# A change to a kernel

A Trainium2 kernel in raw Bass. Each change is traced through the code before it is run; then its result is given, and at the end why.

## The inputs

From the reference program:

~~~python
D_MODEL = 1024
BATCH = 1
SEQ = 256
DEPTH = 2
GRID_W = 64
CTX_LEN = 256
HEAD_DIM = 64
BLOCK = 128
WINDOW = 128
ROPE_BASE = 10000.0
NORM_EPS = 1e-6
NEG_INF = -1e30
N_BRANCH = 4
BRANCH_WIDTH = 256
RW_HEADS = 4
RW_WIDTH = RW_HEADS * HEAD_DIM
RW_DECAY_LORA = 64
RW_AAA_LORA = 64
RW_MV_LORA = 32
RW_GATE_LORA = 128
RW_GN_EPS = 64e-5
SW_HEADS = 4
SW_KV_HEADS = 2
MLA_HEADS = 4
MLA_NOPE = 64
MLA_ROPE = 32
MLA_V = 64
MLA_Q_RANK = 256
MLA_KV_RANK = 128
GA_HEADS = 4
GA_KV_HEADS = 2
D_FF = 3584
N_EXPERTS = 8
TOP_K = 2
D_FF_EXPERT = 3584
MOE_BLOCK = 128
IN_WIDTHS = (4 * RW_WIDTH,
             SW_HEADS * HEAD_DIM, SW_KV_HEADS * HEAD_DIM, SW_KV_HEADS * HEAD_DIM,
             MLA_Q_RANK, MLA_KV_RANK, MLA_ROPE,
             GA_HEADS * HEAD_DIM, GA_KV_HEADS * HEAD_DIM, GA_KV_HEADS * HEAD_DIM,
             N_BRANCH * D_MODEL)
kernel_name = 'hybrid_flow_backbone'
~~~

The reference program's inputs, by name, type and shape:

~~~text
x: float32 [1, 256, 1024]
c: float32 [1, 1024]
ctx: float32 [1, 256, 1024]
c_ctx: float32 [1024]
w_mod: float32 [2, 1024, 6144]
b_mod: float32 [2, 6144]
norm1: float32 [2, 1024]
norm2: float32 [2, 1024]
w_in: float32 [2, 1024, 6560]
w_branch: float32 [2, 4, 256, 1024]
w_out: float32 [2, 1024, 1024]
rw_mu: float32 [2, 2, 1024]
rw_w0: float32 [2, 2, 256]
rw_w1: float32 [2, 2, 256, 64]
rw_w2: float32 [2, 2, 64, 256]
rw_a0: float32 [2, 2, 256]
rw_a1: float32 [2, 2, 256, 64]
rw_a2: float32 [2, 2, 64, 256]
rw_v0: float32 [1, 256]
rw_v1: float32 [1, 256, 32]
rw_v2: float32 [1, 32, 256]
rw_g1: float32 [2, 256, 128]
rw_g2: float32 [2, 128, 256]
rw_k_k: float32 [2, 256]
rw_k_a: float32 [2, 256]
rw_r_k: float32 [2, 256]
rw_ln_w: float32 [2, 256]
rw_ln_b: float32 [2, 256]
sw_sink: float32 [2, 4]
mla_q_norm: float32 [2, 256]
mla_w_uq: float32 [2, 256, 384]
mla_kv_norm: float32 [2, 128]
mla_w_ukv: float32 [2, 128, 512]
ga_q_norm: float32 [2, 64]
ga_k_norm: float32 [2, 64]
ffn_w1: float32 [1, 1024, 3584]
ffn_w3: float32 [1, 1024, 3584]
ffn_w2: float32 [1, 3584, 1024]
moe_router: float32 [1, 1024, 8]
moe_w1: float32 [1, 8, 1024, 3584]
moe_w3: float32 [1, 8, 1024, 3584]
moe_w2: float32 [1, 8, 3584, 1024]
final_norm: float32 [1024]
~~~

## The kernel

This version passes the check below. Parts that the changes do not touch are left out, as marked.

~~~python
import numpy as np
import concourse.bass as bass
from concourse import mybir
from contextlib import ExitStack
P = 128
D = 1024
KD = D // P
CTX = 256
LAT = 256
TOK = CTX + LAT
DEPTH = 2
# ... lines 12 to 18 stand in the diff
CH = 128
NCH = TOK // CH
HD = 64
EXPERTS = 8
FF = 3584
FT = FF // P
# ... lines 25 to 31 stand in the diff
BIG_PLACES = (1, 2)
PLACE_OF_PASS = (3, 1, 4, 2, 5, 6, 7)
LARGEST = BIG_PASSES[0]
LAST_TURN = 2
AGAIN = 5
PASSES = EXPERTS + AGAIN
MOD_UNITS = 6 * D // UC
NEG = -1e30
F32 = mybir.dt.float32
I32 = mybir.dt.int32
F32R = mybir.dt.float32r
VEC = {}
_n = 0
for _name, _w in (("c", 8), ("cc", 8), ("b_mod", 96), ("norm1", 16), ("norm2", 16), ("final", 8), ("mu", 32),
                  ("w0", 8), ("a0", 8), ("v0", 2), ("k_k", 4), ("k_a", 4), ("r_k", 4), ("ln_w", 4), ("ln_b", 4),
                  ("mla_q", 4), ("mla_kv", 2), ("ga_q", 2), ("ga_k", 2), ("sink", 8), ("eps", 1), ("eps_kk", 1),
                  ("eps_gn", 1)):
    VEC[_name] = _n
    _n += _w
NVEC = _n
SM = {}
_n = 0
for _name, _w in (("w1", 256), ("a1", 256), ("g1", 256), ("v1", 64), ("w2", 256), ("a2", 256), ("g2", 256),
                  ("v2", 256), ("uq", 768), ("ukv", 512)):
    SM[_name] = _n
    _n += _w
NSM = _n
CN = {}
_n = 0
for _name, _w in (("ones", 128), ("sel", 4), ("ident", 128), ("heads", 128), ("rot64", 128), ("rot96", 128), ("tri", 128),
                  ("cos64", 256), ("sin64", 256), ("cos96", 256), ("sin96", 256), ("band", 512),
                  ("strict0", 128), ("strict1", 128), ("incl0", 128), ("incl1", 128),
                  ("near0", 64), ("near1", 64), ("far0", 64), ("far1", 64), ("eye64", 64), ("iota", 256), ("lane8", 8), ("sel8", 8), ("place", 7), ("fold", MORE)):
    CN[_name] = _n
    _n += _w
NCN = _n
FIRST_CN = CN["heads"]
PROJ_UNITS, MERGE_UNITS, OUT_UNITS = 10, 20, 4
MIXER_UNITS = PROJ_UNITS + MERGE_UNITS + OUT_UNITS
FFN_IN_UNITS, FFN_OUT_UNITS = 2 * PAIRS, FT // 2
NORM_MOD_COUNT = 5
EARLY_RING = 4
DENSE_UNITS = EARLY_RING + 2 * (MOD_UNITS - 2 * D // UC) + 2 * D // UC - NORM_MOD_COUNT + 2 * MIXER_UNITS + FFN_IN_UNITS + FFN_OUT_UNITS
EARLY_MODS = 2 * D // UC
EARLY_ORDER = [m for pair in range(EARLY_MODS // 2) for m in (pair, EARLY_MODS // 2 + pair)]
NORM_MODS = ([(1, EARLY_MODS + n) for n in range(3)], [(1, EARLY_MODS + 3 + n) for n in range(2)])
NORM_MOD_TILES = ((0, 4, 16), (30, 34))
assert NORM_MOD_COUNT == sum(len(mods) for mods in NORM_MODS)
ATTENTION_MODS = ([(0, m) for m in range(EARLY_MODS, MOD_UNITS)] + [(1, m) for m in range(EARLY_MODS)],
                  [(1, m) for m in range(EARLY_MODS + NORM_MOD_COUNT, MOD_UNITS)])
ATTENTION_IN = [EARLY_RING + PROJ_UNITS]
ATTENTION_IN.append(ATTENTION_IN[0] + len(ATTENTION_MODS[0]) + MERGE_UNITS + OUT_UNITS + FFN_IN_UNITS + FFN_OUT_UNITS
                    + PROJ_UNITS)
MOD_AT = {(0, m): n for n, m in enumerate(EARLY_ORDER[:EARLY_RING])}
for _at, _mods in zip(ATTENTION_IN, ATTENTION_MODS):
    MOD_AT.update({lm: _at + n for n, lm in enumerate(_mods)})
LAYER_UNITS = tuple([at - PROJ_UNITS + u for u in range(PROJ_UNITS)] + [at + len(mods) + u for u in range(rest)]
                    for at, mods, rest in zip(ATTENTION_IN, ATTENTION_MODS,
                                              (MERGE_UNITS + OUT_UNITS + FFN_IN_UNITS + FFN_OUT_UNITS,
                                               MERGE_UNITS + OUT_UNITS)))
assert LAYER_UNITS[1][-1] == DENSE_UNITS - 1
HALVES = [(u, b) for units in LAYER_UNITS for u in units for b in range(2)]
LAYER_END = (2 * len(LAYER_UNITS[0]), len(HALVES))
LAYER_START = (0, LAYER_END[0])
ATT_AT, GATE_AT = 8, 2 * PROJ_UNITS
OUT_AT = GATE_AT + 2 * MERGE_UNITS
FFN_AT = 2 * MIXER_UNITS
DOWN_AT = FFN_AT + 2 * FFN_IN_UNITS
NORM_MOD_AT = DENSE_UNITS + EXPERTS * MOE_UNITS
EARLY_AT = NORM_MOD_AT + NORM_MOD_COUNT
ALL_UNITS = EARLY_AT + EARLY_MODS - EARLY_RING
assert MOE_UNITS % AGAIN_RING == 0 and MOE_UNITS % AHEAD == 0 and AHEAD <= AGAIN_RING <= MOE_RING
NT = 44
R_, K_, V_, Z_ = 8, 10, 12, 14
KK_, G_, KS_, TMP_ = 0, 2, 4, 6
TH_, AH_, GH_, VH_ = 16, 17, 18, 19
LW_, Q_, A_, KDIR_ = 20, 22, 24, 26
HATS_ = 28
Y_, VT_ = 18, 14
BK_, E0_, E1_, D8_, FG_, M_, AR2_ = 6, 20, 21, 23, 24, 36, 40
# ... lines 112 to 120 left out
NSQ, NR = {"n1": 16, "n2": 30, "final": 30}, {"n1": 24, "n2": 38, "final": 38}
# ... lines 122 to 147 left out
def backbone(nc, wstream, small, vecs, consts, router, xin, out, known):
# ... lines 149 to 151 left out
    with ctx:
# ... lines 153 to 157 left out
        spare_units = sb("spare_units", [P, 2, UW])
        ring = sb("ring", [P, RING, UW])
        high_at = nc.sbuf_base
        ring_at = high_at - 4 * RING * UW
# ... lines 162 to 166 left out
        arena = sb("arena", [P, NT, TOK])
# ... lines 168 to 194 left out
        unit_loaded = [sem(f"unit_loaded{i}") for i in range(RING)]
        moe_loaded = [sem(f"moe_loaded{i}") for i in range(MOE_RING)]
# ... lines 197 to 202 left out
        products = sem("products")
        vectors = sem("vectors")
# ... lines 205 to 208 left out
        def done(*step):
            name, value = book.known.get(step, ("products", 1))
            return by_name[name], value
        def T(i, n=1):
            return arena[:, i, :] if n == 1 else arena[:, i:i + n, :]
# ... lines 214 to 217 left out
        def S(name, at=0, n=128):
# ... lines 219 to 251 left out
            return lat if l == DEPTH - 1 else lat + [(0, CTX), (P, CTX)]
        def pairs_of(l):
            return [(br, q, nk, i, hs) for br in range(3) for q, nk in q_blocks(l) for i, hs in enumerate(((0, 3), (1, 2)))]
        def steps_of(l):
            return len(pairs_of(l)) + 3
        def mods_at(l, n):
            twice = max(0, len(ATTENTION_MODS[l]) - len(pairs_of(l)))
            return range(2 * n, 2 * n + 2) if n < twice else range(n + twice, n + twice + 1) if n + twice < len(ATTENTION_MODS[l]) else ()
        def weights_due(l, n):
            return GATE_AT + 2 * (n - len(pairs_of(l)) + 2)
        def gate_tiles_of(l, n):
            per, first = (1, 12) if l == 0 else (2, 8)
            return range(max(0, per * (n - first)), max(0, min(KD, per * (n - first + 1))))
        rope_jobs = [("qc", 0), ("qc", 1), ("qc", 2), ("qc", 3), ("kpe", 0), ("gaq", 0), ("gaq", 1), ("gak", 0),
                     ("swk", 0), ("swq", 0), ("swq", 1)]
        rope_tile = {"swq": SWQ, "swk": SWK, "gaq": GAQ, "gak": GAK, "qc": QC, "kpe": KPE}
        norm_jobs = [("mla_q", [CQ, CQ + 1], 256), ("mla_kv", [CKV], 128), ("ga_q", [GAQ], HD), ("ga_q", [GAQ + 1], HD),
                     ("ga_k", [GAK], HD)]
        norm_bank = (6, 7, 4, 5, 6)
        def lo(l):
            return 0 if l < DEPTH - 1 else CTX
        def key_only(l, name):
            return 0 if name in ("swk", "gak", "kpe", "ga_k", "mla_kv") else lo(l)
        def token_blocks(cols):
            return list(enumerate(range(cols.start, cols.stop, P)))
        def acc_tokens(t):
            return Shifted(acc[:, t, :])
        def attention_products(l):
            q, a = slice(lo(l), TOK), slice(0, TOK)
            return [(CQ, P, q), (CQ + 1, P, q), (CKV, P, a), (KPE, 96, a), (GAQ, P, q), (GAQ + 1, P, q),
                    (GAK, P, a), (SWK, P, a), (SWQ, P, q), (SWQ + 1, P, q)]
        spread = T(KDIR_ + 1).rearrange("p (c n) -> p c n", c=NCH)
        router_w = sb("router_w", [P, KD, 32])
        router_shift = sb("router_shift", [P, KD, EXPERTS])
        shift_logit = sb("shift_logit", [P, EXPERTS])
        logit, pick1, pick2 = sb("logit", [P, 2, 8]), sb("pick1", [P, 2, 8]), sb("pick2", [P, 2, 8])
        picked = sb("picked", [P, 2, 8])
        scan8, gate8, rank8 = sb("scan8", [P, 2, 8]), sb("gate8", [P, 2, 8]), sb("rank8", [P, 2, 8])
        top = sb("top", [P, 2, 2])
        topd = sb("topd", [P, 2])
        pass_rank, pass_gate = sb("pass_rank", [P, 2, PASSES + 1]), sb("pass_gate", [P, 2, PASSES + 1])
        ftm = T(0, 4).rearrange("p a b -> p (a b)").rearrange("p (t d) -> p t d", t=2)
        acc = T(4, 4).rearrange("p a b -> p (a b)").rearrange("p (k t) -> p k t", k=KD)
        def part(name, shape, at):
            return nc.alloc_sbuf_tensor_at(name, shape, F32R, offset=at)
        def tile_at(i):
            return arena_at + 4 * TOK * i
        wh = part("weights_high", [P, 4, HALF], high_at)
        ring_low = part("weights_low", [P, RING, UW], ring_at)
        more = T(25, 12).rearrange("p a b -> p (a b)").rearrange("p (s w) -> p s w", s=3)
        more_low = part("more_weights_low", [P, 3, UW], tile_at(25))
        past_layers, past_tables = vfirst_at, (cn_at + 4 * CN["sin64"] + 127) // 128 * 128
        assert past_tables + 4 * UW <= cn_at + 4 * CN["iota"]
        layers_at = past_layers + 4 * (2 * TOK + NSM - UW)
        layers_unit = nc.alloc_sbuf_tensor_at("layers_unit", [P, UW], F32, offset=layers_at)
        layers_low = part("layers_low", [P, UW], layers_at)
        tables_unit = nc.alloc_sbuf_tensor_at("tables_unit", [P, UW], F32, offset=past_tables)
        spare_low = part("spare_low", [P, 2, UW], spare_at)
        tables_low = part("tables_low", [P, UW], past_tables)
        def split_tiles(name, i, n=KD):
            return part(name, [P, n, TOK], tile_at(i))
        h_low = part("h_low", [P, KD, TOK], hT_at)
        h_parts = {"rwkv": (split_tiles("h_high_rwkv", 28), split_tiles("h_low_rwkv", 36)),
                   "attention": (split_tiles("h_high_attention", 28), split_tiles("h_low_attention", 36)),
                   "gates": (split_tiles("h_high_gates", 8), h_low),
                   "ffn": (split_tiles("h_high_ffn", 30), h_low)}
        y_high = (split_tiles("y_high0", 16, 4), split_tiles("y_high1", 40, 4))
        y_low = split_tiles("y_low", 0)
        m_high, m_low = split_tiles("m_high", 8), split_tiles("m_low", MT)
        hid_high, hid_low = split_tiles("hid_high", 38, 4), split_tiles("hid_low", 0, FT)
        def norm_mod_room(t):
            return T(t, 4).rearrange("p a b -> p (a b)")
        def early_room(i):
            return norm_mod_room(4 * i)
        def early_banks(n):
            return 4 + n % 2, 6 + n % 2
        def norm_mods(part_):
            return list(enumerate(NORM_MODS[part_])), ((5, 6, 7), (1, 2))[part_]
        def slot_memory(s):
            if s < EARLY_SLOTS:
# ... lines 332 to 337 stand in the diff
            return slot_memory((MOE_UNITS * i + q) % MOE_RING if isinstance(i, int) else q % AGAIN_RING)
        def unit_landed(i, q):
            if isinstance(i, int):
# ... lines 341 to 350 stand in the diff
        xh = part("tokens_high", [P, KD, SLOTS], tile_at(8))
        xl = part("tokens_low", [P, KD, SLOTS], tile_at(10))
        gh = part("hidden_high", [P, FT, SLOTS], tile_at(14))
        xs = nc.alloc_sbuf_tensor_at("tokens", [P, KD, SMALL], F32, offset=tile_at(8))
        gs = nc.alloc_sbuf_tensor_at("hidden", [P, FT, SMALL], F32, offset=tile_at(14))
        gl = part("hidden_low", [P, FT, SLOTS], hT_at)
        def order_room(name, shape, at, dt=F32):
            return nc.alloc_sbuf_tensor_at(name, shape, dt, offset=hT_at + 4 * (FT * SLOTS + at))
        over_f = order_room("over_f", [P, PASSES + 2], 0)
        over_i = order_room("over_i", [P, PASSES + 2], 16, I32)
        shift_of = order_room("shift_of", [P, AGAIN + 1], 32)
        count8, place8, room8, more8, until8, since8, left8 = (
            order_room(f"{name}8", [P, EXPERTS], 40 + EXPERTS * n)
            for n, name in enumerate(("count", "place", "room", "more", "until", "since", "left")))
        over8 = order_room("over8", [P, EXPERTS, EXPERTS], 96)
        chosen = order_room("chosen", [P, PASSES, EXPERTS], 160)
        chosen_of = order_room("chosen_of", [P, PASSES, EXPERTS], 272)
        halves_of = (T(10)[0:SMALL, :], T(11)[0:SMALL, :])
        gact = T(12).rearrange("p (a f) -> p a f", a=2)
        ghid = T(13).rearrange("p (a f) -> p a f", a=2)
        ys = part("y_rows_high", [P, D], tile_at(21))
        yl = part("y_rows_low", [P, D], tile_at(41))
        slot_gate = rs[:, 0:1]
        pm = T(23).rearrange("p (g t s) -> p g t s", g=2, t=2)
        ptg = part("slot_rows", [P, LAT], tile_at(24))
        gh2 = nc.alloc_sbuf_tensor_at("more_hidden", [P, FT, MORE], F32, offset=past_layers)
        gact2 = nc.alloc_sbuf_tensor_at("more_gact", [P, 2, 2, MORE], F32, offset=past_layers + 4 * FT * MORE)
        ptg2 = part("more_slot_rows", [P, LAT], past_layers + 4 * (FT + 4) * MORE)
        x2 = nc.alloc_sbuf_tensor_at("more_tokens", [P, KD, MORE], F32, offset=past_layers + 4 * ((FT + 4) * MORE + LAT))
        assert past_layers + 4 * ((FT + 4 + KD) * MORE + LAT) <= layers_at
        halves2 = nc.alloc_sbuf_tensor_at("more_halves", [P, 2, 2 * UC], F32, offset=state_at)
        ys2 = part("more_rows_high", [P, D // 2], hT_at)
        yl2 = part("more_rows_low", [P, D // 2], hT_at + 4 * (D // 2))
        slot_gate2 = rs[:, 1:2]
        pm2 = T(ROWS).rearrange("p (g t s) -> p g t s", g=2, t=2)
        more_products, more_scalars, more_vectors = sem("more_products"), sem("more_scalars"), sem("more_vectors")
        by_name.update({s.name: s for s in (more_products, more_scalars, more_vectors)})
        e_products, e_scalars, e_vectors = sem("e_products"), sem("e_scalars"), sem("e_vectors")
        moe_used = sem("moe_used")
        half_out, half_added = sem("half_out"), sem("half_added")
        by_name.update({s.name: s for s in (e_products, e_scalars, e_vectors, moe_used)})
        def per_pass(s):
            return MOE_UNITS if s is moe_used else book.known.get(("pass", s.name), 1)
        def in_pass(i, *step):
            name, value = book.known.get(step, ("e_products", 1))
            s = by_name[name]
            return s, (i + 1) * per_pass(s) + value
        BOUNDARY = [(name, b) for name in ("y kept", "gathered kept", "gathered low") for b in range(2)] + \
            [(name, q) for name in ("next high", "next low") for q in range(AHEAD - (name == "next low"))]
        def more_bank(p):
            return bank[6 + p % 2 if p else 4]
        def is_small(i):
            return not isinstance(i, int) or i not in BIG_PASSES
        def small_turn(i):
            return PAIRS * (i - (sum(b < i for b in BIG_PASSES) if isinstance(i, int) else len(BIG_PASSES)))
        def pass_end(s, kind):
            mark = ("pass", s.name)
            assert book.known_next.get(mark, book.reached(s)) == book.reached(s), (mark, kind)
            book.known_next[mark] = book.reached(s)
            for step in BOUNDARY:
                name, value = book.marks.get((kind, *step), (None, 0))
                if name == s.name:
                    assert book.known_next.get(step, (name, value)) == (name, value), (step, kind)
                    book.known_next[step] = (name, value)
        block = ctx.enter_context(nc.Block())
        @block.sync
        def _(sp):
            sp.dma_start(vec[:], vecs).then_inc(vec_loaded, 16)
            for k in (0, KD // 2):
                sp.dma_start(xT[:, k:k + KD // 2, :], xin[:, k:k + KD // 2, :]).then_inc(x_loaded, 16)
            for u in range(RING):
                sp.dma_start(ring[:, u, :], wstream[u]).then_inc(unit_loaded[u], 16)
            scratch = {units[0] + u: l for l, units in enumerate(LAYER_UNITS) for u in (5, 6, 7)}
            assert all(u % RING for u in scratch)
            norm_mods_at = {LAYER_UNITS[0][OUT_AT // 2] + RING: (0, done("branch product", 0, 31)),
                            LAYER_UNITS[0][DOWN_AT // 2] + RING: (1, done("w3", 0, FT - 1))}
            early_slots = {DENSE_UNITS - 3 * EARLY_SLOTS + 3 * s: s for s in range(EARLY_SLOTS)}
            for u in range(RING, DENSE_UNITS):
                if u in norm_mods_at:
                    part_, room_free = norm_mods_at[u]
                    sp.wait_ge(*room_free)
                    for i, t in enumerate(NORM_MOD_TILES[part_]):
                        sp.dma_start(norm_mod_room(t), wstream[NORM_MOD_AT + part_ * len(NORM_MODS[0]) + i])\
                            .then_inc(norm_mods_loaded, 16)
                if u in early_slots:
                    s = early_slots[u]
                    sp.wait_ge(*done("branch product", 1, 3))
                    sp.dma_start(moe_slot(0, s)[0], wstream[DENSE_UNITS + s]).then_inc(moe_loaded[s], 16)
                sp.wait_ge(unit_used, u - RING + 1)
                if u in scratch:
                    sp.wait_ge(*done("hats", scratch[u], 1, 1))
                sp.dma_start(ring[:, u % RING, :], wstream[u]).then_inc(unit_loaded[u % RING], 16)
                if u == RING:
                    for i in range(EARLY_MODS - EARLY_RING):
                        sp.dma_start(early_room(i), wstream[EARLY_AT + i]).then_inc(early_mod_loaded[i], 16)
                if u == RING + 1:
                    sp.dma_start(cn[:, FIRST_CN:NCN], consts[:, FIRST_CN:NCN]).then_inc(const_loaded, 16)
# ... lines 448 to 454 stand in the diff
                sp.dma_start(moe_slot(0, s)[0], wstream[DENSE_UNITS + s]).then_inc(moe_loaded[s], 16)
            def first_unit(i):
                e = sp.value_load(over_i[0:1, bass.ds(i + 1, 1)], min_val=0, max_val=EXPERTS - 1)
                return sp.snap(e * MOE_UNITS + DENSE_UNITS)
            for i in range(EXPERTS):
                if i == 1:
                    sp.wait_ge(*done("over"))
                first = first_unit(i) if i else DENSE_UNITS
                for q in range(0 if i else MOE_RING, MOE_UNITS):
                    sp.wait_ge(moe_used, (i + 1) * MOE_UNITS + q - MOE_RING + 1)
                    sp.dma_start(moe_slot(i, q)[0], wstream[first + q]).then_inc(unit_landed(i, q)[0], 16)
            sp.wait_ge(*done("over again"))
            again = sp.value_load(over_i[0:1, 0:1], min_val=0, max_val=AGAIN)
            with sp.If(again > 0):
                sp.wait_ge(moe_used, (EXPERTS + 1) * MOE_UNITS)
                with sp.Fori(0, again) as j:
                    first = first_unit(j + EXPERTS)
                    for q in range(MOE_UNITS):
                        sp.wait_ge(moe_used, j * MOE_UNITS + ((EXPERTS + 1) * MOE_UNITS + q - AGAIN_RING + 1))
                        sp.dma_start(moe_slot(j, q)[0], wstream[first + q]).then_inc(again_loaded[q % AGAIN_RING], 16)
            for k in (0, KD // 2):
                sp.wait_ge(*done("final", k + KD // 2 - 1))
                sp.dma_start(out[:, k:k + KD // 2, :], hT[:, k:k + KD // 2, CTX:TOK]).then_inc(out_stored, 16)
            sp.wait_ge(out_stored, 32)
        @block.tensor
        def _(pe):
            def mm(o, lhsT, rhs, first=True, last=True):
                return nc.tensor.matmul(o, lhsT, rhs, start=first, stop=last)
            def unread(n, b, width=LAT):
                for _ in range(n):
                    mm(bank[b][:, 0:width], C("ones"), C("cos64", width) if width == LAT else C("ones", width))
            def three(o, left, right, first, last):
                mm(o, left[0], right[0], first, False)
                mm(o, left[0], right[1], False, False)
                return mm(o, left[1], right[0], False, last)
            half = [0]
            def next_half():
                j = half[0]
                half[0] += 1
                u, cols = half_at(j)
                pe.wait_ge(*done("weights low", j))
                return j, wh[:, j % 4, :], ring_low[:, u % RING, cols]
            def half_done(ins, j, *step):
                u, _ = half_at(j)
                ins.then_inc(*tick(unit_used if j % 2 else products, *step))
                book.same(step, ("used", j))
            def project(o, w, stage, l, cols, width=P):
                high, low = h_parts[stage]
                for k in range(KD):
                    pe.wait_ge(*done("h low", stage, l, k))
                    left = (w[0][:, k * P:k * P + width], w[1][:, k * P:k * P + width])
                    ins = three(o, left, (high[:, k, cols], low[:, k, cols]), k == 0, k == KD - 1)
                return ins
            def mod_row(l, m, b):
                u = MOD_AT[l, m]
                pe.wait_ge(unit_loaded[u % RING], 16 * (u // RING + 1))
                mod_row_of(ring[:, u % RING, :], b).then_inc(*tick(unit_used, "mod row product", l, m))
            def norm_mod_row(part_, i):
                (l, m), b = NORM_MODS[part_][i], norm_mods(part_)[1][i]
                pe.wait_ge(norm_mods_loaded, 16 * (len(NORM_MODS[0]) * (1 + part_) - part_))
                mod_row_of(norm_mod_room(NORM_MOD_TILES[part_][i]), b).then_inc(*tick(products, "mod row product", l, m))
            def norm_mod_turns(part_):
                for i, (l, m) in norm_mods(part_)[0]:
                    mod_turn(l, m, i, norm_mods(part_)[1][i])
            def mod_row_of(w, b):
                for k in range(KD):
                    for c in range(2):
                        g = 2 * (k % 2) + c
                        at = k * UC + c * P
                        ins = mm(bank[b][32 * g:32 * g + 32, 0:P], csil[:, k, :], w[:, at:at + P], k < 2, k >= KD - 2)
                return ins
            def mod_turn(l, m, half, b):
                pe.wait_ge(*done("mod row", l, m))
                mm(bank[b][:, UC:UC + 4], T(ROWS)[:, half * P:(half + 1) * P], C("sel", 4))\
                    .then_inc(*tick(products, "mod product", l, m))
            def early_row(n):
                m, b = EARLY_ORDER[n], early_banks(n)[0]
                if n < EARLY_RING:
                    mod_row(0, m, b)
                else:
# ... lines 535 to 572 left out
            def spread_root(tag, cols, b):
                pe.wait_ge(*done("diagonal", tag))
                mm(bank[b][:, cols], C("ones"), T(NR[tag[0]])[:, cols]).then_inc(*tick(products, "root spread", tag))
# ... lines 576 to 649 left out
            def kk_spread(l):
                pe.wait_ge(*done("kk scale", l))
                pe.wait_ge(*done("spread", l))
                for j in range(2):
                    for c in range(NCH):
                        ins = mm(bank[4 + j][:, c * CH:(c + 1) * CH], spread[:, c, :], T(KDIR_)[:, j * CH:(j + 1) * CH])
                    ins.then_inc(*tick(products, "kk spread", l, j))
# ... lines 657 to 892 left out
            def attention_in(l):
# ... lines 894 to 912 left out
                def norm_sum(n):
                    name, tiles, width = norm_jobs[n]
                    cols = slice(key_only(l, name), TOK)
                    pe.wait_ge(*(done("y root", l, n) if n < 2 else done("k taken", l, n - 2)))
# ... lines 917 to 921 left out
                def q_up(h):
                    pe.wait_ge(*(done("branch a", l, h) if h < 2 else done("prep root", l, h - 2)))
# ... lines 924 to 938 left out
                def rotate(n):
# ... lines 940 to 942 left out
                    elif name in ("gaq", "gak"):
# ... lines 944 to 948 left out
                    else:
                        pe.wait_ge(*(done("prep root", l, n + 1) if n else done("k taken", l, 3)))
# ... lines 951 to 955 left out
                def values(b):
# ... lines 957 to 970 left out
                    elif b == 3:
# ... lines 972 to 1011 left out
            def attention(l):
                pairs, mods = pairs_of(l), ATTENTION_MODS[l]
                def scores(n):
                    br, q, nk, _, hs = pairs[n]
                    if n == 0:
# ... lines 1017 to 1019 left out
                        pe.wait_ge(*done("kpe spread", l, 3))
# ... lines 1021 to 1097 left out
            def merge(l):
# ... lines 1099 to 1151 left out
                mean_square_of_sum(("n2", l), cols, 4)
# ... lines 1153 to 1159 left out
                spread_root(("n2", l), cols, 4)
# ... lines 1161 to 1287 left out
            def expert_pass(i, wide_next=False):
# ... lines 1289 to 1304 left out
                def by_unit(q, factors, low_done, beside=None):
                    low = moe_slot(i, q)[1]
                    high = moe_high(q)
                    pe.wait_ge(*(here("high", q) if q >= AHEAD else before("next high", q)))
# ... lines 1309 to 1319 left out
                def more_ahead(q):
# ... lines 1321 to 1325 left out
                    elif q < MOE_UNITS - 2:
# ... lines 1327 to 1352 left out
                for p in range(PAIRS):
                    for b in range(2):
# ... lines 1355 to 1364 left out
                        if wide:
                            by_unit(q, [(bank[3 + p % 2][:], (xh[:, 4 * b + k, :], xl[:, 4 * b + k, :]),
                                         slice(k * TOK, (k + 1) * TOK), b == 0 and k == 0, b == 1 and k == 3)
                                        for k in range(4)],
                                    here("low", q) if q >= AHEAD - 1 else before("next low", q),
# ... lines 1370 to 1402 left out
                for b in range(2):
                    if b == 0:
                        pe.wait_ge(*here("gates kept"))
                    elif wide:
# ... lines 1407 to 1472 left out
        def _(act):
# ... lines 1474 to 1478 left out
            def root(o, i, scale, eps, *step):
# ... lines 1480 to 1482 left out
            def rms_root(tag, cols, b):
                act.wait_ge(*done("mean square", tag))
                n = len(token_blocks(cols))
                root(token_root[:, 0:n], bank[b][:, 0:2 * n].rearrange("p (t c) -> p t c", c=2)[:, :, 0], 1.0 / D,
                     V("eps"), "root", tag)
            def squares(tag, cols, after, b=0, first_weights=None, begin=KD):
                f(nm[:, 3:4], V("eps"), ACT.Sqrt)
                for k in range(KD):
                    act.wait_ge(*done("residual", *after, k))
                    square(tag, k, cols)
                    if tag[0] == "n2" and k < KD // 2:
# ... lines 1494 to 1496 left out
                if tag == ("n2", 1):
# ... lines 1498 to 1526 left out
            def weights_high(upto):
                while split[0] < upto:
# ... lines 1529 to 1531 left out
                    act.wait_ge(unit_loaded[u % RING], 16 * (u // RING + 1))
                    if j >= 4:
                        act.wait_ge(*done("used", j - 4))
                    f(wh[:, j % 4, :], ring[:, u % RING, cols], ACT.Copy).then_inc(*tick(scalars, "weights high", j))
# ... lines 1536 to 1576 left out
            for l in range(DEPTH):
# ... lines 1578 to 1613 left out
                def second_exps(j, part_):
# ... lines 1615 to 1619 left out
                    elif part_ == 1:
# ... lines 1621 to 1631 left out
                for i, t in enumerate(IN_ORDER):
# ... lines 1633 to 1645 left out
                    if i == 4:
                        act.wait_ge(*done("kk sum", l))
                        root(T(KDIR_)[:, 0:2 * CH], bank[4][:, 0:2 * CH], 1.0, V("eps_kk"), "kk root", l)
                        f(T(KDIR_ + 1).rearrange("p (g n) -> p g n", n=HD),
                          C("ident").rearrange("p (g n) -> p g n", n=16)[:, :, 0:1].to_broadcast([P, 2 * NCH, HD]),
                          ACT.Copy).then_inc(*tick(scalars, "spread", l))
# ... lines 1652 to 1729 left out
                for j in range(2):
                    act.wait_ge(*done("y var", l, j))
                    root(T(Q_ + j)[:, cols], bank[6 + j][:, cols], 1.0 / HD, V("eps_gn"), "y root", l, j)
# ... lines 1733 to 1751 left out
                def norm_root(n):
# ... lines 1753 to 1755 left out
                    root(T(SQ[n])[:, ncols], bank[norm_bank[n]][:, ncols], 1.0 / width, V("eps"), "prep root", l, n)
# ... lines 1757 to 1783 left out
                for h in range(4):
                    act.wait_ge(*done("roped", l, 4))
                    f(T(KC + h)[HD:96, :], T(KPE)[HD:96, :], ACT.Copy).then_inc(*tick(scalars, "kpe spread", l, h))
# ... lines 1787 to 1860 left out
                squares(("n2", l), cols, (l, 1), 4, at + FFN_AT, KD if l else KD // 2)
# ... lines 1862 to 1892 left out
            def expert_pass(i, wide_next=False):
# ... lines 1894 to 1905 left out
                def high(q):
                    if not wide or not AHEAD <= q < MOE_UNITS:
# ... lines 1908 to 1910 left out
                    act.wait_ge(*here("spent", q - AHEAD))
                    f(moe_high(q), moe_slot(i, q)[0], ACT.Copy).then_inc(*tick(e_scalars, kind, "high", q))
                def next_high(q):
# ... lines 1914 to 1917 left out
                    if wide:
                        act.wait_ge(*here("spent", MOE_UNITS + q - AHEAD))
# ... lines 1920 to 1949 left out
                for p in range(PAIRS):
                    if full:
                        more_half(p)
                    high(2 * p + AHEAD)
# ... lines 1954 to 1963 left out
                    high(2 * p + AHEAD + 1)
# ... lines 1965 to 1985 left out
                for q in range(2 * PAIRS + AHEAD, MOE_UNITS):
                    high(q)
                    if q == 2 * PAIRS + AHEAD + LAST_TURN:
                        keep_hidden(PAIRS - 1)
                for q in range(AHEAD):
                    if q == AHEAD - 1:
# ... lines 1992 to 1999 left out
                act.wait_ge(*(here("next high", AHEAD - 1) if wide_next else here("y high", 1)))
# ... lines 2001 to 2019 left out
        def _(dve):
# ... lines 2021 to 2041 left out
            def diagonal(tag, cols):
                n = len(token_blocks(cols))
                dve.wait_ge(*done("root", tag))
# ... lines 2045 to 2092 left out
            def first_scale():
# ... lines 2094 to 2103 left out
                dve.wait_ge(*done("root spread", tag))
# ... lines 2105 to 2130 left out
            def scale_x(tag, cols, l=None, stage=None, beside=None, between=None):
                if tag == ("n2", 1):
# ... lines 2133 to 2138 left out
                if tag == ("n2", 1):
                    logits()
                    pick_largest(0)
                scale = bank[{"n1": 3, "n2": 4}[tag[0]]]
                dve.wait_ge(*done("root spread", tag))
                for k in range(KD + 3 if stage else KD):
# ... lines 2145 to 2148 left out
                    if tag == ("n2", 1):
# ... lines 2150 to 2155 left out
            def weights_low(upto):
                while split[0] < upto:
# ... lines 2158 to 2161 left out
                    step(vx.tensor_tensor(ring_low[:, u % RING, cols], ring[:, u % RING, cols],
                                          wh[:, j % 4, :].bitcast(F32), ALU.subtract), "weights low", j)
# ... lines 2164 to 2175 left out
            def features(l):
                at = LAYER_START[l]
                weights_low(at + 4)
                for i, t in enumerate(IN_ORDER):
# ... lines 2180 to 2194 left out
                    if i == 4:
                        dve.wait_ge(*done("kk root", l))
# ... lines 2197 to 2200 left out
                    if i == 5:
                        own()
                        for j in range(2):
                            dve.wait_ge(*done("kk spread", l, j))
# ... lines 2205 to 2359 left out
            def solve(l, n):
# ... lines 2361 to 2367 left out
                elif n < 4:
# ... lines 2369 to 2381 left out
                elif n < 4:
                    second_hats(l, n - 2)
                elif n >= 6:
# ... lines 2385 to 2402 left out
            def head_norm(l):
# ... lines 2404 to 2413 left out
                for j in range(2):
                    dve.wait_ge(*done("y root", l, j))
# ... lines 2416 to 2426 left out
            def attention_prep(l):
                at, lat = LAYER_START[l] + ATT_AT, slice(CTX, TOK)
                def norm(n):
                    name, tiles, width = norm_jobs[n]
                    cols = slice(key_only(l, name), TOK)
                    dve.wait_ge(*done("prep root", l, n))
# ... lines 2433 to 2529 left out
            def merge(l):
# ... lines 2531 to 2561 left out
                for t in range(KD):
# ... lines 2563 to 2573 left out
                    if t >= 2:
                        add_square(("n2", l), t - 1, cols)
# ... lines 2576 to 2580 left out
            for l in range(DEPTH):
# ... lines 2582 to 2598 left out
                scale_x(("n2", l), slice(lo(l), TOK), l, None if l else "ffn")
# ... lines 2600 to 2738 left out
            def expert_pass(i, wide_next=False):
# ... lines 2740 to 2749 left out
                def low(q):
                    if not wide or not AHEAD <= q < MOE_UNITS:
# ... lines 2752 to 2789 left out
                if wide:
                    dve.wait_ge(*before("next high", AHEAD - 1))
                    if full:
                        dve.wait_ge(*done("more spent", AHEAD - 1))
                    rest(i, AHEAD - 1).then_inc(*tick(e_vectors, kind, "low", AHEAD - 1))
                else:
                    book.leave_out(e_vectors)
                for p in range(PAIRS):
                    low(2 * p + AHEAD)
# ... lines 2799 to 2808 left out
                    low(2 * p + AHEAD + 1)
# ... lines 2810 to 2838 left out
                for q in range(2 * PAIRS + AHEAD, MOE_UNITS):
                    low(q)
                    if q == 2 * PAIRS + AHEAD + LAST_TURN:
                        hidden_low(PAIRS - 1)
                for q in range(AHEAD - 1):
# ... lines 2844 to 2877 left out
            dve.wait_ge(*done("root spread", ("final",)))
# ... lines 2879 to 2882 left out
def layouts(x, ctx, c, c_ctx, w_mod, b_mod, norm1, norm2, w_in, w_branch, w_out, rw_mu, rw_w0, rw_w1, rw_w2,
# ... lines 2884 to 2886 left out
    stream = np.zeros((ALL_UNITS, P, UW), np.float32)
# ... lines 2888 to 2945 left out
    e = stream[n:NORM_MOD_AT].reshape(EXPERTS, MOE_UNITS, P, UW)
# ... lines 2947 to 3058 left out
~~~

## The check

Each version is built for the chip and then run in the instruction-level simulator with its race detector on. The run must end, and the outputs must be finite and agree with the reference within bounds. A version can fail by a data race, a semaphore race, a deadlock, NaN or inf, wrong values, a read of memory that it has not written, or a refusal by the build. The simulator fills memory that was never written with NaN and refuses most reads of bytes that still belong to an earlier tile. The race detector takes semaphore waits and drains, with what follows from them, as order. Queue order serves between TensorE's matmuls and transposes, except in the row-tile case below; on another engine it does not order a compute instruction's write after an earlier compute instruction's read, whatever the distance. It also counts as data races, when nothing orders them, two engines on one PSUM bank and 32-partition quadrant, reads included; two matmuls from different row tiles of one tiling mode into one bank and quadrant; and two Pool instructions in which different Q7 cores both read or both write the same 16 partitions, the cores being counted from each operand's start partition. A wait on an engine's compute instruction covers its earlier compute instructions. Most reads of SBUF or PSUM bytes last written under another tensor's name are refused, padding included.

## Change 1, to the kernel above

~~~diff
--- before.py
+++ after.py
@@ -12,7 +12,7 @@
 UW = 2048
 UC = UW // KD
 RING = 4
-MOE_RING = 11
+MOE_RING = 12
 AGAIN_RING = 7
 EARLY_SLOTS = 4
 HALF = UW // 2
@@ -25,7 +25,7 @@
 PAIRS = FF // UC
 SLOTS = 128
 MOE_UNITS = 3 * PAIRS
-AHEAD = 3
+AHEAD = 2
 SMALL = SLOTS // 2
 MORE = SLOTS // 4
 BIG_PASSES = (2, 4)
@@ -332,6 +332,8 @@
                 return ((spare_units[:, 0, :], spare_low[:, 0, :]), (spare_units[:, 1, :], spare_low[:, 1, :]),
                         (layers_unit[:, :], layers_low[:, :]), (tables_unit[:, :], tables_low[:, :]))[s]
             s -= EARLY_SLOTS
+            if s == RING + 3:
+                return last_unit, last_low[:, :]
             r = (DENSE_UNITS + s) % RING
             return (ring[:, r, :], ring_low[:, r, :]) if s < RING else (more[:, s - RING, :], more_low[:, s - RING, :])
         def moe_slot(i, q):
@@ -341,10 +343,11 @@
                 n = MOE_UNITS * i + q
                 return moe_loaded[n % MOE_RING], 16 * (n // MOE_RING + 1)
             return again_loaded[q % AGAIN_RING], (i - EXPERTS) * (16 * MOE_UNITS // AGAIN_RING) + 16 * (q // AGAIN_RING + 1)
-        more_high = part("more_weights_high", [P, UW], tile_at(37))
+        last_unit = T(37, 4).rearrange("p a b -> p (a b)")
+        last_low = part("last_weights_low", [P, UW], tile_at(37))
         def moe_high(q):
             a = q % AHEAD
-            return more_high[:, :] if a == 2 else wh[:, 2 * a:2 * a + 2, :].rearrange("p a w -> p (a w)")
+            return wh[:, 2 * a:2 * a + 2, :].rearrange("p a w -> p (a w)")
         def half_at(j):
             u, b = HALVES[j]
             return u, slice(b * HALF, (b + 1) * HALF)
@@ -448,7 +451,9 @@
                     sp.dma_start(sm[:], small[0]).then_inc(small_loaded, 16)
                     sp.dma_start(router_w[:], router).then_inc(router_loaded, 16)
             for s in range(EARLY_SLOTS, MOE_RING):
-                if s < EARLY_SLOTS + RING:
+                if s == MOE_RING - 1:
+                    sp.wait_ge(*done("root spread", ("n2", 1)))
+                elif s < EARLY_SLOTS + RING:
                     sp.wait_ge(unit_used, DENSE_UNITS - RING + 1 + s - EARLY_SLOTS)
                 else:
                     sp.wait_ge(*done("root", ("n2", 1)))
~~~

### Trace

**Step 1. The diff by hunk.**
- `MOE_RING` 11 → 12: length of `moe_loaded`, slot index modulo, SP waits on `moe_used`.
- `AHEAD` 3 → 2: `moe_high` buffers, `BOUNDARY`, the `high`/`low` schedules on ACT, DVE and PE.
- `slot_memory`: index `RING + 3` after subtraction returns `last_unit`, `last_low`.
- `more_high` goes; `last_unit` (arena tiles 37 to 40) and `last_low` (same bytes) arrive.
- `moe_high`: only the halves of `wh`.
- SP prologue: `s == MOE_RING - 1` waits for `done("root spread", ("n2", 1))`.

**Step 2. Constants.** UC = 2048/8 = 256, PAIRS = 3584/256 = 14, MOE_UNITS = 42. The assert needs 42 % 7 = 0, 42 % 2 = 0 and 2 <= 7 <= 12. All hold.

**Step 3. Slot map and sizes.** Slots 0 to 3 are the early ones. Slots 4 to 7 give s = 0 to 3, in `ring`. Slots 8 to 10 give s = 4 to 6, so `more[:, 0..2, :]`, tiles 25 to 36. Slot 11 gives s = 7 = RING + 3, caught by the new test before `more[:, 3, :]` could be indexed. A tile is 512 × 4 = 2048 bytes; `T(37, 4)` flattens to 2048 floats, [P, UW], and `last_low` starts at `tile_at(37)` with the same 8192 bytes. `yl` starts at tile 41, so it does not overlap. No arena growth occurs. `last_unit` is assigned before the Block, where the printed calls to `moe_slot` run, so the closure finds the name.

**Step 4. Ring counts on SP.** For i = 0 the loop starts at q = 12 and waits for `moe_used` >= 42 + 12 - 12 + 1 = 43: unit 0 is spent, and slot 12 % 12 = 0 is its slot. For i = 1, q = 0, n = 42, slot 6; the wait is 84 + 0 - 11 = 73 = 42 + 31, so units 0 to 30 are spent, and unit 30 is the last holder of slot 6. For i = 7, q = 41, n = 335, slot 11; the wait is 336 + 41 - 11 = 366 = 42 + 324, covering unit 323, which is 323 % 12 = 11. `unit_landed` gives 16 × (335 // 12 + 1) = 448 on `moe_loaded[11]`, which receives its 28 loads. The same index and divisor are used on both sides, and a semaphore's next load waits for use of the last one. No two in-flight loads share a semaphore, the DMA hazard that the Trainium skill's DMA page warns of.

**Step 5. Again passes.** `moe_slot` takes q % 7, slots 0 to 6, and never slot 11. SP first waits for `moe_used` >= 9 × 42, so all 336 ordinary units are spent whatever the ring length was. The again counts do not use `MOE_RING`.

**Step 6. Are tiles 37 to 40 free when slot 11 is first filled?** Earlier uses named in print are `h_high_ffn` and norm-mod room (through tile 37), `hid_high` (38 to 41), `y_high1` (40 to 43), the n2 squares from `NSQ["n2"] = 30`, and `NR["n2"] = 38`. Tile 38 is the dangerous one: `spread_root` reads `T(NR[tag[0]])[:, cols]` on PE after DVE's diagonal. A wait on `root` alone would let the DMA overwrite it. The new branch waits instead for `tick(products, "root spread", tag)`, put on that very matmul. The spread waits for `diagonal` on DVE, and `diagonal` waits for `root` on ACT. Their earlier instructions are therefore ordered too: squares, merge reads of `y_high1`, and layer 0 work. The spread's own increment covers earlier PE reads.

**Step 7. After that point, before the passes.** Named buffers of the MoE phase are `ftm` 0 to 3, `acc` 4 to 7, tokens 8 to 11, `gact`/`ghid` 12 and 13, hidden 14 to 20, rows 21 and 22, `pm` 23, `ptg` 24 and `yl` 41 and 42. None is in 37 to 40. `pm2 = T(ROWS)` cannot be located, since the value of `ROWS` is left out; it was live beside `more_high` in the passing code's wide pass. Bodies of `scale_x` are left out in part and not guessed at.

**Step 8. Can the new SP wait stall?** At s = 11 SP has already issued slots 0 to 10 and all dense units. The n2 spread depends on PE, ACT and DVE work fed by those units, not on slot 11. SP had already waited for `root` of the same tag, directly before. The wait adds no cycle.

**Step 9. The two high buffers.** `moe_high(0)` is `wh[:, 0:2, :]`, `moe_high(1)` is `wh[:, 2:4, :]`; each is 2 × 1024 = 2048 columns. ACT's `high(q)` waits for `here("spent", q - AHEAD)`: unit 2 for unit 0, unit 17 for unit 15, unit 41 for unit 39, always the prior holder by parity. `next_high` after a wide pass waits for 40 + q: units 40 and 41. PE reads unit 0 and 1 after `before("next high", q)`, units from 2 after `here("high", q)`. No buffer is overwritten unread.

**Step 10. Low parts.** `BOUNDARY` holds next high 0 and 1, next low 0. DVE makes the first low part in the former pass (`range(AHEAD - 1)`), then `rest(i, 1)` after `before("next high", 1)`. PE takes low 0 from before and low 1 from here: `q >= AHEAD - 1`. Units 2 to 29 come from the pair loop (2p + 2 and 2p + 3), 30 to 41 from the tail. There is no gap or repetition.

**Step 11. A cycle with one fewer unit ahead?** In trip p, `high(2p + 2)` waits for unit 2p and `high(2p + 3)` for unit 2p + 1; PE needs neither of these highs to finish those units, whose highs came in trip p - 1. In the tail the last turn is at q = 28 + 2 + 2 = 32, after `high` has waited for unit 30; the old value was 33, again waiting for 30. The hidden part of pair 13 belongs to the last down units, so it is produced in time. The printed chains have no cycle.

**Step 12. The side work of the full pass.** DVE waits for `done("more spent", AHEAD - 1)`, now unit 1, before overwriting it; this follows the constant. `more_ahead` has a literal `q < MOE_UNITS - 2`, and its body is left out. Whether that 2 is tied to the old distance cannot be read, so it remains a residual risk but no finding.

**Step 13. Names and final norm.** DMA writes slot 11 as arena, ACT copies it as arena, DVE writes `last_low` after that, PE reads `last_low`; the next DMA rewrites all 8192 bytes as arena. The last load is unit 335 in slot 11. The final norm rewrites squares 30 to 37 and diagonal 38 as arena before reading them, after the passes have spent that unit.

**Step 14. Weighing.** No printed line gives a fault. The riskiest new access is the slot 11 DMA over tile 38, closed by `sp.wait_ge(*done("root spread", ("n2", 1)))`. The forecast is a pass, with doubt left for the unseen more-work schedule and the hidden lines between the spread and pass 0.

Verdict before the run: it passes the check (chance of passing: 75 in 100).

### Result

The version passed the check. It also gave the right result on a Trainium2 chip.

## Why change 1 passed

A near version failed with a data race:

~~~text
RaceCondition: Single-core race (core 0)
WRITE(arena) without proper synchronization with prior op READ(arena) which is PE instruction #9909, but this WRITE is only synchronized with PE instructions through #9906. The current op is SDMA packets on HWDGE queue of SP (qSPDynamicHW) engines 0,1,2,3,4,5,6,7,8,9,10,11,12,13,14,15 (#175 on engine 0).
Prior Instruction I-16518 :  PE Matmult wait:S[vectors]>=1449 out=[dt.float32@bank4_set+256:[[512, 128], [1, 256]]] in=[dt.float32@arena_set+19712:[[22528, 128], [1, 256]], dt.float32@cn_set:[[3451, 128], [1, 128]]] start_tensor_calc=True stop_tensor_calc=True tile_size=(128, 128) tile_position=(0, 0)  update:S[products]++1
[cut]
~~~

From that version to this one:

~~~diff
--- before.py
+++ after.py
@@ -452,5 +452,7 @@
                     sp.dma_start(router_w[:], router).then_inc(router_loaded, 16)
             for s in range(EARLY_SLOTS, MOE_RING):
-                if s < EARLY_SLOTS + RING:
+                if s == MOE_RING - 1:
+                    sp.wait_ge(*done("root spread", ("n2", 1)))
+                elif s < EARLY_SLOTS + RING:
                     sp.wait_ge(unit_used, DENSE_UNITS - RING + 1 + s - EARLY_SLOTS)
                 else:
~~~

The riskiest access is the first load of the new slot 11. `last_unit = T(37, 4)` covers arena tiles 37 to 40, and `NR["n2"]` is 38, so the load overwrites the tile that `spread_root` reads in `T(NR[tag[0]])[:, cols]`.

The line that keeps it right is `sp.wait_ge(*done("root spread", ("n2", 1)))`. That semaphore value comes from the `.then_inc(*tick(products, "root spread", tag))` on the reading matmul itself, so the matmul has finished before the DMA starts.

In the near version slot 11 fell into the branch that waits for `done("root", ("n2", 1))`. That increment comes from ScalarE, before `diagonal` on VectorE and before the spread on TensorE. The message fits: the prior READ is PE #9909, while the SP write is ordered only through #9906. Its operand `arena_set+19712` is tile 38 plus 256 elements (38 × 512 + 256), with 256 columns: the latent columns of `NR`. It waits on `vectors` and increments `products`, as the spread does. The message does not name the slot, but of the printed SP loads into the arena only slot 11 reaches tile 38, and the repair changes only the wait of its first load, so it is that load.

Slots 8 to 10 keep the `root` wait safely as far as this read goes, since `more` is tiles 25 to 36. The rule is the checker's, and the message shows a case of it: before a DMA overwrites what a compute instruction reads, semaphore waits or drains, with what follows from them, must cover the last such reader.

The trace in hindsight. Step 6 decided it. It picked tile 38, said that a wait on `root` alone would let the DMA overwrite it, and closed the risk with the increment on the spread matmul; the near version's message confirms that. Recounted: the wait for unit 335 is 366, unit 323 held the same slot 11, and its semaphore reaches 448 after 28 loads.

Step 6's list of earlier uses named in print is incomplete: `h_low_rwkv` and `h_low_attention` (`split_tiles` at 36, so tiles 36 to 43) also cover tiles 37 to 40. `project` reads them on TensorE before the spread, so the same wait covers those reads.

Step 7 left `ROWS` and parts of `scale_x` open, and step 12 left the body behind `q < MOE_UNITS - 2` open. The pass, in the simulator and on the chip, shows no failure from them in these runs; paths that the inputs did not take are not run.

To carry over. When a DMA ring gains a slot in memory reused from an earlier phase, list every tile that the slot covers and make its first load wait on the last reader's own increment or on a later step that follows from it, not on an earlier step of the same chain.
